# A change to a kernel

A Trainium2 kernel in raw Bass. Each change is traced through the code before it is run; then its result is given, and at the end why.

## The inputs

From the reference program:

~~~python
D_MODEL = 2048
BATCH = 1
SEQ = 256
DEPTH = 2
MIX_WIDTH = 2048
CONV_WIDTH = 1024
CONV_KERNEL = 31
MOBA_HEADS = 8
MOBA_HEAD_DIM = 128
MOBA_WIDTH = MOBA_HEADS * MOBA_HEAD_DIM
MOBA_BLOCK = 256
MOBA_TOPK = 3
MOBA_QCHUNK = 32
EVEN_IN = 3 * CONV_WIDTH + 4 * MOBA_WIDTH
DSA_HEADS = 16
DSA_HEAD_DIM = 128
DSA_WIDTH = DSA_HEADS * DSA_HEAD_DIM
Q_LORA = 512
KV_LORA = 256
IDX_HEADS = 16
IDX_DIM = 64
DSA_TOPK_MAX = 256
DSA_QCHUNK = 128
ODD_IN = Q_LORA + KV_LORA + IDX_DIM + IDX_HEADS + DSA_WIDTH
N_EVEN = (DEPTH + 1) // 2
N_ODD = DEPTH // 2
EPS = 1e-6
DEPTH_2 = 1
N_DN_HEADS = 8
DN_HEAD_DIM = 128
DN_WIDTH = N_DN_HEADS * DN_HEAD_DIM
N_FOURIER_GROUPS = 8
FOURIER_GROUP_DIM = 128
FOURIER_WIDTH = N_FOURIER_GROUPS * FOURIER_GROUP_DIM
CONV_WIDTH_2 = 5
CHUNK = 64
D_FF = 4 * D_MODEL
N_BRANCHES = 2
SPLIT_SIZES = (DN_WIDTH, DN_WIDTH, DN_WIDTH, DN_WIDTH, FOURIER_WIDTH, 4 * N_DN_HEADS, N_BRANCHES * D_MODEL)
IN_WIDTH = int(sum(SPLIT_SIZES))
def setup_inputs(seed=0):
    out = dict(first_inputs(seed))
    for name, value in second_inputs(seed + 1).items():
        if name != "x":
            out[name + "_2"] = value
    return out
def setup_inputs(seed=0):
    import zlib
    import numpy as np
    out = dict(_drawn_inputs(seed))
    spreads = {}
    factors = {'even_norm': 7.755,
     'even_b_glu': 8.0,
     'even_b_dw': 6.25,
     'even_conv_ln_g': 8.0,
     'even_conv_ln_b': 8.0,
     'even_b_pw': 7.255,
     'odd_norm': 4.294,
     'odd_q_norm': 5.846,
     'odd_kv_norm': 8.0,
     'odd_ik_ln_g': 5.805,
     'odd_ik_ln_b': 6.809,
     'g_mix_2': 4.341,
     'g_dn_head_2': 22.498,
     'g_mlp_2': 12.021,
     'g_final_2': 8.425}
    for name, (base, spread) in spreads.items():
        noise = np.random.default_rng([zlib.crc32(name.encode()), seed]).standard_normal(out[name].shape)
        drawn = base * np.exp(spread * noise) if base else spread * noise
        out[name] = jnp.asarray(drawn.astype(out[name].dtype))
    for name, factor in factors.items():
        out[name] = (out[name] * factor).astype(out[name].dtype)
    return out
~~~

## The kernel

This version passes the check below. Parts that the changes do not touch are left out, as marked.

~~~python
from contextlib import ExitStack
from itertools import count
import numpy as np
import concourse.bass as bass
from concourse import mybir
F32 = mybir.dt.float32
F32R = mybir.dt.float32r
BF16 = mybir.dt.bfloat16
ALU = mybir.AluOpType
ACT = mybir.ActivationFunctionType
AX = mybir.AxisListType
P = 128
# ... lines 13 to 33 left out
ROWS = {}
# ... lines 35 to 43 left out
N_ROWS = _rows()
N_PACKS = -(-N_ROWS // P)
ZB = 56
Z_AVAL, Z_AGT, Z_AGATE, Z_Q, Z_K, Z_V, Z_BGATE = (8 * n for n in range(7))
Z_OGATE, Z_IQ = 0, 40
# ... lines 49 to 75 left out
OPLAN = ((40, 42, 43, 44), (44, 46, 47, 48), (48, 50, 51, 52), (52, 54, 55, 56), (56, 58, 59, 60), (60, 62, 63, 64),
# ... lines 77 to 81 left out
BASE = 16
HALF = BASE // 2
# ... lines 84 to 88 left out
class Steps:
    def __init__(self, sem, names, first=0):
        self.sem = sem
        self.first = first
# ... lines 93 to 98 left out
    def done(self, r):
        return r * self.n + self.first
# ... lines 101 to 121 left out
PW, PW_G = UNIT0["even_w_pw"], GROUP0["even_w_pw"]
# ... lines 123 to 131 left out
def build(nc, t, out):
    ctx = ExitStack()
    with ctx:
        def sb(name, shape, dt=F32):
            return ctx.enter_context(nc.sbuf_tensor(name, shape, dt))
        def sem(name):
            return ctx.enter_context(nc.semaphore(name))
        opened = []
        def steps(name, names):
            return Steps(sem(name), names)
# ... lines 142 to 155 left out
        ident = sb("ident", [P, P])
        ones = sb("ones", [P, P])
        eps = sb("eps", [P, 1])
        one = sb("one", [P, 1])
# ... lines 160 to 166 left out
        opening = sb("opening", [P, 20])
        iw = sb("iw", [P, TT, IH])
        own5 = sb("own5", [P, 5, T])
        ikt = own5[:, 4, :]
# ... lines 171 to 177 stand in the diff
        sc_w = b[:, 0:2, :, :].rearrange("p a s n -> p (a s n)").rearrange("p (c h n) -> p c h n", c=DC, h=2)
        sc_feat = z[0:64, 52:54, :].rearrange("p a b -> p (a b)")
        lin_ps = ctx.enter_context(nc.psum_tensor("lin_ps", [P, 4, 512], F32))
        ps = ctx.enter_context(nc.psum_tensor("ps", [P, 4, 512], F32))
        raw_in = [sem(f"raw_in{s}") for s in range(SLOTS)]
        part_hi = steps("part_hi", [f"{u}{k}" for u, n in enumerate(PARTS) for k in range(n - 1)])
        part_lo = steps("part_lo", [f"{u}{k}" for u, n in enumerate(PARTS) for k in range(n - 1)])
# ... lines 185 to 195 left out
        gain_in = sem("gain_in")
        small_in = sem("small_in")
        table_in = sem("table_in")
# ... lines 199 to 208 stand in the diff
        nm_sq = from_one("nm_sq", [f"s{n}{q}" for n in range(NB) for q in range(TT)])
        nm_rt = from_one("nm_rt", ["root0", "root1"])
        nm_red = from_one("nm_red", ["red"])
# ... lines 212 to 216 left out
        mg_rs = steps("mg_rs", ["c1", "c2", "t0", "t1", "e1", "r1"])
# ... lines 218 to 245 left out
        at_mask = steps("at_mask", ["m0", "m1", "low0", "low1"])
# ... lines 247 to 254 left out
        ix_pe = steps("ix_pe", [f"idx{c}" for c in range(8)])
        ix_dve = steps("ix_dve", ["zero"] + [f"s{c}{k}{q}" for c in range(8) for k in range(2) for q in range(TT)])
        tk_dve = steps("tk_dve", ["fill"] + [f"{y}{r}{q}" for r in range(8) for y in ("max", "rep") for q in range(2)] + ["sel", "am0", "am1", "low0", "low1"])
# ... lines 258 to 264 stand in the diff
        fo_act = steps("fo_act", [f"ab{n}" for n in range(7)] + ["ab", "odd", "hi"])
        fo_zero = steps("fo_zero", ["neg", "zero"])
        fo_pe = steps("fo_pe", ["ab", "o"])
# ... lines 268 to 281 stand in the diff
        mx_hi = steps("mx_hi", ["hi"])
        ml_dve = rounds("ml_dve", ["sq", "hi", "lo"])
        gains = z[:, 0:8, :].rearrange("p a b -> p (a b)")
# ... lines 285 to 289 left out
        def late(r, c):
# ... lines 291 to 313 left out
        class Way:
            def __init__(self, w, two, both):
                self.w = w
                self.x_ps, self.y_ps = ps[:, 2 * w, :], ps[:, 2 * w + 1, :]
# ... lines 318 to 320 left out
                self.v_feat = two[2][:, 1, :]
                self.qk = four(two[2])
                self.decay = self.mm4 = four(two[3])
# ... lines 324 to 336 stand in the diff
                    + [scr[:, n, :].rearrange("p (a b) -> p a b", a=2) for n in range(4)],
                    scr[:, 0:2, :].rearrange("p a b -> p (a b)"))]
        BETA, GG, GC, EG, REM, ER, NEG, AA = range(8)
# ... lines 340 to 342 left out
        def pack(name, src, c0=0, w=P):
            r, done, rows = ROWS[name], 0, src.shape[0]
            while done < rows:
                k, at = divmod(r + done, P)
                n = min(rows - done, P - at)
                consts[min(k, 1)].append((pk[at:at + n, k * P + c0:k * P + c0 + w], src[done:done + n, :]))
# ... lines 349 to 361 left out
        def _(sp):
# ... lines 363 to 414 left out
            for k, names in enumerate((("dt_bias_fwd_2", "dt_bias_bwd_2"), ("a_log_fwd_2", "a_log_bwd_2"))):
                for d, name in enumerate(names):
                    sp.dma_start(dtb[:, k, d * HN:(d + 1) * HN],
                                 t[name].rearrange("(a n) -> a n", a=1).broadcast_to([P, HN])).then_inc(small_in, 16)
# ... lines 419 to 499 left out
        def _(pool):
# ... lines 501 to 528 left out
        def _(act):
# ... lines 530 to 596 left out
            def part(u, k):
# ... lines 598 to 631 left out
            act.wait_ge(op_dve.sem, op_dve.at("m1"))
# ... lines 633 to 640 left out
            def gates(i):
                act.wait_ge(group_free, 2 * i + 2)
                act.wait_ge(tp_ev, 1)
                for y in range(2):
                    gate, row = z[:, Z_AGT + 2 * i + y, :], ROWS["even_b_glu"] + 8 + 2 * i + y
# ... lines 646 to 655 left out
            act.wait_ge(ln_pe.sem, ln_pe.at("t2"))
            for c in range(8):
                part = ps[:, c // 2, (c % 2) * T:(c % 2 + 1) * T]
# ... lines 659 to 719 left out
            act.wait_ge(gt_pe.sem, gt_pe.at("rows"))
# ... lines 721 to 756 left out
            def silu(n, first, last):
                act.wait_ge(group_free, OG[f"gate{last}"] + 1)
                rows = z[:, Z_OGATE + 2 * first:Z_OGATE + 2 * last + 2, :]
# ... lines 760 to 763 left out
            for r in range(8):
                first, second, third, end = OPLAN[r]
# ... lines 766 to 816 left out
            for j in range(6, 32):
# ... lines 818 to 826 left out
                if j == 11:
                    for w in range(2):
                        act.wait_ge(da_dve[w].sem, da_dve[w].at("olo", HO // 2 - 1))
                    act.dma_start(gains, t["final_norm"].rearrange("(a n) -> a n", a=1).broadcast_to([P, D])).then_inc(gain_in, 16)
# ... lines 831 to 874 left out
            for g in range(FG):
# ... lines 876 to 878 left out
                if g == 0:
# ... lines 880 to 882 left out
                    act.wait_ge(fo_zero.sem, fo_zero.at("neg"))
                half = P // 2
                for q in range(TT):
                    row, own = z[:, 48 + q, :], ps[:, 2, q * P:(q + 1) * P]
                    for place, part, scale in ((row[:, 0:half + 1], own[:, 0:half + 1], r_pairs), (row[:, half + 1:P], own[:, half - 1:0:-1], r_pairs),
                                               (row[:, P + 1:P + half], own[:, half + 1:P], r_pairs),
                                               (row[:, P + half + 1:T], own[:, P - 1:half:-1], neg_pairs)):
                        nc.scalar.activation(place, part, ACT.Copy, scale=scale[:, q:q + 1]).then_inc(fo_act.sem, 1)
# ... lines 891 to 897 left out
                if g == 1:
                    act.wait_ge(sc_act.sem, sc_act.at("e"))
                    nc.scalar.activation(stat[:, 0:32], stat[:, 0:32], ACT.Ln, bias=one[:, 0:1]).then_inc(sc_act.sem, 1)
# ... lines 901 to 912 left out
                if g == 6:
                    act.wait_ge(sc_pe.sem, sc_pe.at("rows"))
                    nc.scalar.activation(scr[0:HN, 3, :], ps[0:HN, 0, :], ACT.Copy).then_inc(sc_act.sem, 1)
                    act.wait_ge(sc_act.sem, sc_act.at("rows"))
                    act.dma_start(gc_far, scr[0:HN, 3, :]).then_inc(gc_out, 16)
            for p in range(PAIRS):
                def fill(*ns):
                    for n in ns:
                        u = FILL + 28 * p + n
                        hi(u, u % SLOTS)
                def from_pe(w, name):
                    act.wait_ge(dn_pe[w.w].sem, dn_pe[w.w].at(name, p))
                def from_dve(w, name):
                    act.wait_ge(dn_dve[w.w].sem, dn_dve[w.w].at(name, p))
                def silus(w):
                    own = dn_act[w.w]
                    from_dve(w, f"cv1{NT - 1}")
                    nc.scalar.activation(w.feat.rearrange("p a n -> p (a n)"), w.x_ps, ACT.Silu).then_inc(own.sem, 1)
# ... lines 931 to 944 left out
                def betas(w):
                    own, h = dn_act[w.w], 2 * p + w.w
                    from_dve(w, "rn")
# ... lines 948 to 954 left out
                def decays(w):
                    from_dve(w, "dmin")
                    nc.scalar.activation(w.decay.rearrange("p a n -> p (a n)"), w.y_ps, ACT.Exp).then_inc(dn_act[w.w].sem, 1)
# ... lines 958 to 970 stand in the diff
                def level(w, name):
                    from_pe(w, name)
                    nc.scalar.activation(w.x.rearrange("p a n -> p (a n)"), w.x_ps, ACT.Copy).then_inc(dn_act[w.w].sem, 1)
                def states(w):
                    from_pe(w, "s")
                    nc.scalar.activation(w.x[:, 0:2, :].rearrange("p a n -> p (a n)"), w.y_ps[:, 0:T], ACT.Copy).then_inc(dn_act[w.w].sem, 1)
                def from_state(w):
                    from_pe(w, "qs")
# ... lines 979 to 991 left out
                def upper(w):
                    from_dve(w, "ot")
                    nc.scalar.activation(b[:, 2 * p + w.w, 0, :], w.x_ps[:, 0:T], ACT.Copy).then_inc(dn_act[w.w].sem, 1)
                one_way, other = ways
# ... lines 996 to 1007 left out
                fill(5, 6)
                silus(other)
                fill(7)
                norms(one_way)
                fill(8)
                norms(other)
                decays(one_way)
                betas(one_way)
                fill(9)
# ... lines 1017 to 1030 stand in the diff
                    if p == PAIRS - 1 and n < 19:
                        act.wait_ge(group_free, FILL_G + 24)
                        gate = z[:, 8 * (n - 15):8 * (n - 15) + 6, :]
                        nc.scalar.activation(gate, gate, ACT.Sigmoid).then_inc(mx_act.sem, 1)
                fill(21)
                for l in (4, 5, 6):
                    for w in ways:
                        level(w, f"x{l}")
                    fill(18 + l)
                for w in ways:
# ... lines 1041 to 1055 left out
            def mixed(i):
# ... lines 1057 to 1062 left out
                nc.scalar.activation(a[:, bass.ds(i * 2, 2), 0, :], lin_ps[:, bank:bank + 2, T:2 * T], ACT.Copy).then_inc(mx_hi.sem, 1)
# ... lines 1064 to 1070 left out
            act.dma_start(gains, t["g_final_2"].rearrange("(a n) -> a n", a=1).broadcast_to([P, D])).then_inc(gain_in, 16)
# ... lines 1072 to 1087 left out
        def _(dve):
            nc.vector.memset(ones[:], 1.0).then_inc(bld, 1)
            nc.vector.memset(eps[:], EPS).then_inc(bld, 1)
            nc.vector.memset(one[:], 1.0).then_inc(bld, 1)
# ... lines 1092 to 1096 left out
            def rest_of(r):
# ... lines 1098 to 1101 left out
                dve.wait_ge(nm_red.sem, nm_red.at("red", r))
# ... lines 1103 to 1171 left out
            nc.vector.tensor_reduce(stat[:, 26:27], sq_sum[:, 0:NB], AX.X, ALU.add).then_inc(own, 1)
# ... lines 1173 to 1180 left out
            dve.wait_ge(op_pe.sem, op_pe.at("rows"))
            nc.vector.tensor_copy(by_row[:], ps[:, 0, T:2 * T]).then_inc(own, 1)
            dve.wait_ge(own, at("rows"))
            def even_out(g):
# ... lines 1185 to 1190 left out
                else:
                    both = lin_ps[:, bank:bank + 2, :].rearrange("p m (s n) -> p m s n", s=2)
# ... lines 1193 to 1232 left out
                    dve.wait_ge(ln_pe.sem, ln_pe.at("t1"))
# ... lines 1234 to 1256 left out
            def e_scores(r, w):
                own, step = at_dve[w].sem, at_dve[w].at
# ... lines 1259 to 1278 left out
            def pw_gate(g):
                dve.wait_ge(unit_used, PW + 2 * g + 2)
                dve.wait_ge(ev_act.sem, ev_act.at("agate"))
                for m in range(2):
                    c = 2 * g + m
                    part = lin_ps[:, 2 * ((PW_G + g) % 2) + m, 0:T]
# ... lines 1285 to 1291 left out
            both = lambda step, r: [step(r, w) for w in range(2)]
# ... lines 1293 to 1320 left out
            def gate_out(n):
                dve.wait_ge(unit_used, OU[f"gate{n}"] + 4)
                dve.wait_ge(gt_act.sem, gt_act.at("rows"))
                bank = 2 * (OG[f"gate{n}"] % 2)
                both = lin_ps[:, bank:bank + 2, :].rearrange("p m (s n) -> p m s n", s=2)
# ... lines 1326 to 1396 left out
            def index(c):
                dve.wait_ge(ix_act.sem, ix_act.at(f"relu{c}"))
                for k in range(2):
                    for q in range(TT):
                        part = ps[:, 2 * (c % 2) + k, 0:P] if q == 0 else ps[:, 2 * (c % 2) + k, P:3 * P]
                        sums_ = score[:, q, 0:P] if q == 0 else score[:, q, :]
                        if c == 0 and k == 0:
                            nc.vector.tensor_scalar(sums_, part, iw[:, q, 0:1], None, ALU.mult).then_inc(ix_dve.sem, 1)
# ... lines 1405 to 1447 left out
            def head_scores(r, w):
                da, step = da_dve[w].sem, da_dve[w].at
# ... lines 1450 to 1453 left out
                dve.wait_ge(da, step("mask", r))
                nc.vector.tensor_reduce(stat[:, 8 * w + 2:8 * w + 4], o_s[w], AX.X, ALU.min).then_inc(da, 1)
# ... lines 1456 to 1497 left out
            def rests():
# ... lines 1499 to 1503 left out
                dve.wait_ge(nm_red.sem, nm_red.at("red", 2))
# ... lines 1505 to 1522 left out
            mk, done = mk_dve.sem, mk_dve.at
# ... lines 1524 to 1527 left out
            def four_out(g):
                dve.wait_ge(unit_used, IN2 + 4 * g + 4)
                nc.vector.tensor_reduce(z[:, Z_F + 2 * g:Z_F + 2 * g + 2, :], halves((IN2_G + g) % 2), AX.X, ALU.add).then_inc(group_free, 1)
            nc.vector.tensor_tensor(in_block, lmask[:, 0], lmask[:, 1], ALU.add).then_inc(mk, 1)
            four_out(0)
            dve.wait_ge(hs_pe.sem, hs_pe.at("rows"))
            nc.vector.tensor_copy(by_row[:], ps[:, 0, 0:T]).then_inc(hs_dve.sem, 1)
            dve.wait_ge(mk, done("a"))
            nc.vector.tensor_tensor(in_block, in_block, lmask[:, 2], ALU.add).then_inc(mk, 1)
            dve.wait_ge(mk, done("b"))
            nc.vector.tensor_tensor(in_block, in_block, lmask[:, 3], ALU.add).then_inc(mk, 1)
            four_out(1)
# ... lines 1540 to 1547 stand in the diff
            dve.wait_ge(mk, done("pick0"))
            nc.vector.tensor_tensor(pick, pick, ident[0:64, 32:64], ALU.add).then_inc(mk, 1)
            four_out(3)
            soft = stat[:, 0:32]
            dve.wait_ge(sc_pe.sem, sc_pe.at("feat"))
            dve.wait_ge(hs_dve.sem, hs_dve.at("rows"))
            nc.vector.tensor_tensor(sc_feat.rearrange("p (s n) -> p s n", s=2), ps[0:64, 0, :].rearrange("p (s n) -> p s n", s=2),
                                    by_row[0:64, :].unsqueeze(1).broadcast_to([64, 2, T]), ALU.mult).then_inc(sc_dve.sem, 1)
# ... lines 1556 to 1562 left out
            dve.wait_ge(sc_dve.sem, sc_dve.at("neg"))
# ... lines 1564 to 1575 left out
            def group_out(k):
# ... lines 1577 to 1579 left out
                rows, place = by_row[:].unsqueeze(1).broadcast_to([P, 2, T]), z[:, r:r + 2, :]
                nc.vector.tensor_tensor(place, lower, rows, ALU.mult).then_inc(gs_dve.sem, 1)
                nc.vector.tensor_tensor(upper, upper, rows, ALU.mult).then_inc(gs_dve.sem, 1)
# ... lines 1583 to 1603 left out
            for p in range(PAIRS):
                def from_pe(w, name):
                    dve.wait_ge(dn_pe[w.w].sem, dn_pe[w.w].at(name, p))
                def from_act(w, name):
                    dve.wait_ge(dn_act[w.w].sem, dn_act[w.w].at(name, p))
                def after(w, name):
                    dve.wait_ge(dn_dve[w.w].sem, dn_dve[w.w].at(name, p))
# ... lines 1611 to 1616 left out
                def conv(w):
                    own, h = dn_dve[w.w].sem, 2 * p + w.w
                    if p:
                        dve.wait_ge(own, dn_dve[w.w].at("lo", p - 1))
# ... lines 1621 to 1630 left out
                def scales(w):
                    own = dn_dve[w.w].sem
                    from_act(w, "n3")
                    nc.vector.tensor_copy(w.tok[:, 0:2, :], four1(w.x_ps)[:, 2:4, :]).then_inc(own, 1)
                    from_act(w, "root")
                    nc.vector.reciprocal(w.norm[:, 6:8], w.norm[:, 4:6]).then_inc(own, 1)
                def log_decay(w):
                    own, y = dn_dve[w.w].sem, four1(w.y_ps)
# ... lines 1639 to 1644 left out
                def blocks_of(w):
                    own, x, y = dn_dve[w.w].sem, four1(w.x_ps), four1(w.y_ps)
                    from_act(w, "exp")
                    from_act(w, "be")
                    from_pe(w, "gram")
                    for n in range(4):
                        nc.vector.scalar_tensor_tensor(out=y[:, n, :], in0=x[:, n % 2, :], scalar=col(BETA, n // 2, n % 2, w),
                                                       in1=w.decay[:, n, :], op0=ALU.mult, op1=ALU.mult).then_inc(own, 1)
                    after(w, "m3")
                    nc.vector.tensor_tensor(dc(w.x), dc(y), in_block.unsqueeze(2).broadcast_to([P, 2, 2, P]), ALU.mult).then_inc(own, 1)
# ... lines 1655 to 1692 stand in the diff
                    from_pe(w, "tu4")
                    blocks = w.xy_ps.rearrange("p (m n) -> p m n", m=8)
                    for rows in (slice(32 * n, 32 * n + 32) for n in range(4)):
                        nc.vector.tensor_tensor(w.tu[rows, :, rows], w.tu[rows, :, rows], blocks[rows, :, rows], ALU.subtract).then_inc(dn_dve[w.w].sem, 1)
                def level5(w):
                    from_pe(w, "tu5")
                    blocks = w.xy_ps.rearrange("p (m n) -> p m n", m=8)
                    for n in range(4):
                        rows, cols = slice(32 * n, 32 * n + 32), slice(32 * (n ^ 1), 32 * (n ^ 1) + 32)
                        if n % 2 == 0:
                            part, upd = w.tu[rows, 2:6, cols], blocks[rows, 2:6, cols]
                        else:
                            part, upd = (v.rearrange("p (a c) n -> p a c n", c=2)[rows, 0:4:3, :, cols] for v in (w.tu, blocks))
                        nc.vector.tensor_tensor(part, part, upd, ALU.subtract).then_inc(dn_dve[w.w].sem, 1)
                def level6(w):
                    from_pe(w, "tu6")
                    for d in range(2):
                        rows, cols = slice(64 * d, 64 * d + 64), slice(64 - 64 * d, P - 64 * d)
                        part = w.u[rows, 2 * d:2 * d + 2, cols]
                        nc.vector.tensor_tensor(part, part, four1(w.y_ps)[rows, 2 * d:2 * d + 2, cols], ALU.subtract).then_inc(dn_dve[w.w].sem, 1)
                def first_values(w):
                    own, x = dn_dve[w.w].sem, four1(w.x_ps)
# ... lines 1715 to 1719 left out
                def rests(w):
                    from_pe(w, "ks")
                    for d in range(2):
                        nc.vector.scalar_tensor_tensor(out=w.r[:, d, :], in0=four1(w.x_ps)[:, d, :], scalar=col(NEG, d, 1 - d, w),
                                                       in1=w.tok[:, 2 + 1 - d, :], op0=ALU.mult, op1=ALU.add).then_inc(dn_dve[w.w].sem, 1)
                def second_values(w):
                    from_pe(w, "y2")
                    for d in range(2):
                        nc.vector.tensor_scalar(w.v_new[:, 2 * d + 1 - d, :], four1(w.x_ps)[:, d, :], col(BETA, d, 1 - d, w), None,
                                                ALU.mult).then_inc(dn_dve[w.w].sem, 1)
                def sums(w):
# ... lines 1731 to 1733 left out
                    nc.vector.tensor_tensor(y, y, w.x[:, 2:4, :], ALU.add).then_inc(dn_dve[w.w].sem, 1)
                def normed_out(w):
                    own = dn_dve[w.w].sem
# ... lines 1737 to 1741 left out
                def gated(w):
                    from_pe(w, "ot")
                    dve.wait_ge(dz_act.sem, dz_act.at("silu", p))
                    nc.vector.scalar_tensor_tensor(out=w.x_ps[:, 0:T], in0=w.x_ps[:, 0:T],
                                                   scalar=vec[:, ROWS["g_dn_head_2"]:ROWS["g_dn_head_2"] + 1],
                                                   in1=z[:, Z_DZ + 2 * p + w.w, :], op0=ALU.mult, op1=ALU.mult).then_inc(dn_dve[w.w].sem, 1)
                def lower(w):
                    from_act(w, "hi")
                    bh = b[:, 2 * p + w.w, :, :]
                    nc.vector.tensor_tensor(bh[:, 1, :], w.x_ps[:, 0:T], bh[:, 0, :].bitcast(F32), ALU.subtract).then_inc(dn_dve[w.w].sem, 1)
                if p == 0:
                    dve.wait_ge(mk, done("pick"))
# ... lines 1754 to 1756 left out
                conv(ways[0])
                if p:
                    group_out(7 * p - 1)
                conv(ways[1])
                group_out(7 * p)
                for w in ways:
                    scales(w)
# ... lines 1764 to 1772 stand in the diff
                    for w in ways:
                        step(w)
                group_out(7 * p + 3)
                for w in ways:
                    level4(w)
                group_out(7 * p + 4)
                for step in (level5, level6, first_values, rests, second_values):
                    for w in ways:
                        step(w)
                group_out(7 * p + 5)
                for step in (sums, normed_out, gated, lower):
# ... lines 1784 to 1787 left out
            def mixed(i):
                for k in range(2):
# ... lines 1790 to 1793 left out
                    both = [lin_ps[:, 2 * n:2 * n + 2, :].rearrange("p m (s n) -> p m s n", s=2) for n in (GROUP0["mix"] % 2, 1 - GROUP0["mix"] % 2)]
                    fr, part = both[1][:, :, 1, :], scr[:, 2 + k].rearrange("p (m n) -> p m n", m=2)
                    twice = lambda v: v.unsqueeze(2).broadcast_to([P, 2, 2, T])
                    nc.vector.tensor_tensor(both[0], both[0], twice(g_up), ALU.mult).then_inc(own, 1)
                    dve.wait_ge(own, at("dng", r))
                    nc.vector.tensor_reduce(up, halves(GROUP0["mix"] % 2), AX.X, ALU.add).then_inc(group_free, 1)
                    dve.wait_ge(unit_used, i * 8 + (UNIT0["mix"] + 4 * k + 4))
                    nc.vector.tensor_tensor(both[1], both[1], twice(g_fr), ALU.mult).then_inc(own, 1)
                    dve.wait_ge(own, at("frg", r))
                    dve.wait_ge(group_free, i * 4 + (GROUP0["mix"] + 2 * k + 1))
                    nc.vector.tensor_tensor(part, both[1][:, :, 0, :], up, ALU.add).then_inc(own, 1)
                    dve.wait_ge(own, at("both", r))
                    nc.vector.tensor_tensor(fr, fr, part, ALU.add).then_inc(own, 1)
# ... lines 1807 to 1810 left out
            dve.wait_ge(dn_dve[1].sem, dn_dve[1].at("lo", PAIRS - 1))
            with dve.Fori(0, 3) as i:
                mixed(i)
            dve.wait_ge(mx_act.sem, mx_act.at("late"))
# ... lines 1815 to 1819 left out
            for ph in range(4):
                g0 = GROUP0["mlp"] + 12 * ph
                with dve.Fori(0, 4) as i:
                    for k in range(2):
# ... lines 1824 to 1828 left out
                        if k == 0:
                            dve.wait_ge(ml_dve.sem, ml_dve.done(r))
                        nc.vector.tensor_reduce(tmp, halves((g0 + k) % 2), AX.X, ALU.add).then_inc(group_free, 1)
# ... lines 1832 to 1854 left out
        def _(pe):
            def vectors(first, n, bank):
                for k in range(first, first + n):
                    rows = min(P, N_ROWS - k * P)
# ... lines 1859 to 1894 left out
            def product(u, g, parity, q, n, slot, src, k0, wait, free, ks=range(UK)):
# ... lines 1896 to 1998 left out
                        pe.wait_ge(op_dve.sem, op_dve.at("rn"))
# ... lines 2000 to 2119 left out
            pe.wait_ge(gt_act.sem, gt_act.at("rows"))
# ... lines 2121 to 2201 left out
            def scores(r):
                for w in range(2):
                    h = 2 * r + w
                    qk = (h // 4) % 2
# ... lines 2206 to 2231 left out
            for r, (n, gate) in enumerate(((1, None), (2, None), (None, (4, 0, 2, 3, 4)), (3, None), (None, (5, 0, 2, 3, 4)),
# ... lines 2233 to 2242 left out
                else:
                    which, q0, q1, q2, q3 = gate
# ... lines 2245 to 2259 left out
            for g in range(4):
# ... lines 2261 to 2268 left out
                if g == 1:
                    pe.wait_ge(hs_dve.sem, hs_dve.at("rows"))
# ... lines 2271 to 2282 left out
            pe.wait_ge(mk_dve.sem, mk_dve.at("pick"))
# ... lines 2284 to 2319 left out
            blk = lambda v, n: v[:, n * P:(n + 1) * P]
            for p in range(PAIRS):
                at = count(2 * 28 * p)
                def fill(n):
                    for k in range(n):
                        unit, half = divmod(next(at), 2)
                        fill_unit(16 + unit, range(half * UK // 2, (half + 1) * UK // 2))
                def from_act(w, name):
                    pe.wait_ge(dn_act[w.w].sem, dn_act[w.w].at(name, p))
                def from_dve(w, name):
                    pe.wait_ge(dn_dve[w.w].sem, dn_dve[w.w].at(name, p))
                def to_tokens(w):
                    from_act(w, "sv")
                    for n in range(4):
                        nc.tensor.transpose(blk(w.x_ps, n), blk(w.feat[:, n // 2, :], n % 2), ident[:])
                    for c in range(TT):
                        m = nc.tensor.transpose(blk(w.y_ps, c), blk(w.v_feat, c), ident[:])
                    m.then_inc(dn_pe[w.w].sem, 1)
                def grams(w):
                    from_act(w, "n3")
                    from_dve(w, "ks")
                    for y in (1, 0):
                        for c in range(TT):
# ... lines 2343 to 2348 stand in the diff
                    if l == 6:
                        return [(halves[n // 2], halves[1 - n // 2])]
                    return [(part(k), part(k if l == 4 else k ^ 1)) for k in (range(4) if l == 4 else range(n // 2, 4, 2))]
                def turns(l):
                    return (0, 2, 1, 3) if l == 6 else range(4)
                def level(l, ready):
                    for w in ways:
                        from_dve(w, ready)
                        for n in turns(l):
                            for k, o in squares(l, n):
                                m = nc.tensor.matmul(w.x_ps[o, P * n + k.start:P * n + k.stop], (w.mm4 if l == 4 else w.m)[k, n, o], w.t[k, n, k],
                                                     start=True, stop=True)
                        m.then_inc(dn_pe[w.w].sem, 1)
                    fill(1)
                    for w in ways:
# ... lines 2364 to 2370 left out
                        m.then_inc(dn_pe[w.w].sem, 1)
                def first_solve(w):
# ... lines 2373 to 2375 left out
                    m.then_inc(dn_pe[w.w].sem, 1)
                def states(w):
# ... lines 2378 to 2380 left out
                    m.then_inc(dn_pe[w.w].sem, 1)
                def from_state(w):
                    from_act(w, "s")
                    from_dve(w, "v11")
                    for y, bank in ((1, w.x_ps), (0, w.y_ps)):
                        for d in range(2):
                            m = nc.tensor.matmul(blk(bank, d), blk(w.feat[:, y, :], 1 - d), w.x[:, d, :], start=True, stop=True)
                        m.then_inc(dn_pe[w.w].sem, 1)
                def second_solve(w):
# ... lines 2390 to 2392 left out
                    m.then_inc(dn_pe[w.w].sem, 1)
                def outputs(w):
# ... lines 2395 to 2399 left out
                    m.then_inc(dn_pe[w.w].sem, 1)
                def outputs_turned(w):
                    from_dve(w, "on")
                    for c in range(TT):
                        m = nc.tensor.transpose(blk(w.x_ps, c), w.u[:, c, :], ident[:])
                    m.then_inc(dn_pe[w.w].sem, 1)
                one_way, other = ways
                fill(7 if p else 8)
                to_tokens(one_way)
                fill(4 if p else 3)
                to_tokens(other)
# ... lines 2411 to 2417 stand in the diff
                for step in (first_solve, states, from_state, second_solve):
                    for w in ways:
                        step(w)
                    fill(1)
                for w in ways:
                    outputs(w)
                fill(4)
                for w in ways:
                    outputs_turned(w)
                fill(2)
            u0, g0 = UNIT0["mix"], GROUP0["mix"]
            for w in range(2):
                pe.wait_ge(dn_dve[w].sem, dn_dve[w].at("lo", PAIRS - 1))
# ... lines 2431 to 2446 left out
def _tables():
# ... lines 2448 to 2455 left out
    for level in range(LEVELS):
        w = 2 ** level
        same = (i[:, None] // (2 * w)) == (i[None, :] // (2 * w))
# ... lines 2459 to 2486 left out
~~~

## The check

Each version is built for the chip and then run in the instruction-level simulator with its race detector on. The run must end, and the outputs must be finite and agree with the reference within bounds. A version can fail by a data race, a semaphore race, a deadlock, NaN or inf, wrong values, a read of memory that it has not written, or a refusal by the build. The simulator fills memory that was never written with NaN and refuses most reads of bytes that still belong to an earlier tile.

## Change 1, to the kernel above

~~~diff
--- before.py
+++ after.py
@@ -171,7 +171,9 @@
         own = own5[:].rearrange("p a b -> p (a b)")
         lmask = own[:, 0:640].bitcast(BF16).rearrange("p (l d i) -> p l d i", l=5, d=2)
         in_block = own[:, 640:768].bitcast(BF16).rearrange("p (d i) -> p d i", d=2)
+        same = own[:, 768:896]
         nth = own[:, 896:912]
+        either, late_row, early_row = own[:, 920:928], own[:, 928:929], own[:, 929:930]
         which = own[:, 912:920]
         pick = own[0:64, 256:288]
         scw = z[:, 50:52, :].rearrange("p a b -> p (a b)")
@@ -199,10 +201,7 @@
         out_done = sem("out_done")
         gc_out = sem("gc_out")
         gc_in = [sem(f"gc_in{w}") for w in range(2)]
-        co_out = [sem(f"co_out{w}") for w in range(2)]
-        co_in = [sem(f"co_in{w}") for w in range(2)]
         gc_far = nc.dram_tensor("gc_far", (HN, 4 * P), F32, kind="Internal").ap()
-        co_far = [nc.dram_tensor(f"co_far{w}", (P, 4 * BASE), F32, kind="Internal").ap() for w in range(2)]
         bld = sem("bld")
         tp_pe = sem("tp_pe")
         tp_ev = sem("tp_ev")
@@ -258,7 +257,7 @@
         da_act = [steps(f"da_act{w}", ["p0", "p1", "n0", "n1", "ohi"]) for w in range(2)]
         da_pe = [steps(f"da_pe{w}", ["s", "pt", "o"]) for w in range(2)]
         da_dve = [steps(f"da_dve{w}", ["mask", "least", "rsum", "ptc", "gate", "olo"]) for w in range(2)]
-        mk_dve = steps("mk_dve", ["a", "b", "c", "neg", "nth", "which", "pick0", "pick"])
+        mk_dve = steps("mk_dve", ["a", "b", "c", "s", "same", "neg", "nth", "either", "late", "early", "which", "pick0", "pick"])
         sc_pe = steps("sc_pe", ["feat", "scal", "cum", "rows"])
         sc_act = steps("sc_act", ["whi", "ea", "b0", "b1", "e", "ln", "eg", "er", "rows"])
         sc_dve = steps("sc_dve", ["wlo", "feat", "a0", "a1", "neg", "abs", "pos", "sp", "nea", "g0", "g1", "gc", "rem", "ne"])
@@ -268,14 +267,14 @@
         fo_dve = steps("fo_dve", ["sum", "diff", "lo"])
         dz_act = steps("dz_act", ["silu"])
         dn_dve = [steps(f"dn_dve{w}", [f"cv{y}{k}" for k in range(NT) for y in range(3)]
-                        + ["ks", "rn", "dsub0", "dsub1", "dsub2", "dsub3", "dmin", "m0", "m1", "m2", "m3", "blk", "red", "dl", "qk", "mm4", "one"]
-                        + [y for n in range(1, BASE) for y in (f"pr{n}", f"su{n}")] + ["ex", "tt0", "tt1"]
+                        + ["ks", "rn", "dsub0", "dsub1", "dsub2", "dsub3", "dmin", "m0", "m1", "m2", "m3", "blk", "red", "t0", "t1", "t2", "t3", "pl0", "pl1", "pl2", "qk", "mm4", "one0", "one1", "x0"]
+                        + [y for n in range(1, BASE) for y in (f"pr{n}", f"su{n}")] + ["ex0", "ex1", "tt0", "tt1"]
                         + [f"l{l}{n}" for l in (4, 5) for n in range(4)] + ["u60", "u61", "vd0", "vd1", "v10", "v11", "ra", "rb", "v20", "v21",
                                                           "o", "orn", "on", "ot", "lo"]) for w in range(2)]
         dn_act = [steps(f"dn_act{w}", ["sqk", "sv", "n0", "n1", "n2", "n3", "root", "vt0", "vt"]
                         + (["r2", "be0", "be", "qe", "exp"] if w else ["exp", "r2", "be0", "be", "qe"]) + ["mc", "x4", "x5", "x6",
                                        "s", "qs0", "qs1", "os0", "os1", "oroot0", "oroot", "hi"]) for w in range(2)]
-        dn_pe = [steps(f"dn_pe{w}", ["tr1", "gram", "x4", "tu4", "x5", "tu5", "x6", "tu6",
+        dn_pe = [steps(f"dn_pe{w}", ["tr1", "gram", "mb", "x4", "tu4", "x5", "tu5", "x6", "tu6",
                                      "y1", "s", "ks", "qs", "y2", "o", "ot"]) for w in range(2)]
         mx_act = steps("mx_act", ["sig0", "sig1", "sig2", "sig3", "late"])
         mx_dve = steps("mx_dve", ["dng", "frg", "both", "sum"])
@@ -324,13 +323,16 @@
                 self.r = self.decay
                 self.tu = both.rearrange("p (m n) -> p m n", m=8)
                 self.rhs = both
-                self.coef = both
+                self.placed = both[:, 0:4 * HALF * (BASE - 1)].rearrange("p (n r j) -> p n r j", n=4, r=HALF)
+                self.coef = self.x_ps[:, 0:4 * HALF * (BASE - 1)].rearrange("p (n r j) -> p n r j", n=4, r=HALF)
                 self.t, self.u = self.tu[:, 0:4, :], self.tu[:, 4:8, :]
                 self.v_dec = self.t
                 self.m = self.v_new = four(two[6])
                 self.x = four(two[7])
-                self.sums, self.inv, self.prod = (self.x_ps[:, 64 * k:64 * k + 64].rearrange("p (n i) -> p n i", n=4) for k in range(3))
-                self.rows = own[:, 64 * w:64 * w + 64].rearrange("p (n i) -> p n i", n=4)
+                self.sums = self.x_ps[:, 0:4 * BASE].rearrange("p (n i) -> p n i", n=4)
+                self.ends = self.x_ps[:, 4 * BASE:4 * BASE + 4 * (HALF - 1)].rearrange("p (n i) -> p n i", n=4)
+                self.inv, self.prod = (own[:, 128 * k + 64 * w:128 * k + 64 * w + 64].rearrange("p (n i) -> p n i", n=4) for k in range(2))
+                self.part = own[:, 288 + 32 * w:288 + 32 * w + 4 * (HALF - 1)].rearrange("p (n i) -> p n i", n=4)
                 self.norm = stat[:, 32 + 8 * w:40 + 8 * w]
         ways = [Way(0, [z[:, 40 + 2 * n:42 + 2 * n, :] for n in range(8)], z[:, 48:52, :].rearrange("p a b -> p (a b)")),
                 Way(1, [z[:, 32 + 2 * n:34 + 2 * n, :] for n in range(4)]
@@ -958,13 +960,6 @@
                 def decay_rows(w, k):
                     act.dma_start(w.x.rearrange("p a n -> p (a n)"),
                                   gc_far[2 * k + w.w:2 * k + w.w + 1, :].broadcast_to([P, 4 * P])).then_inc(gc_in[w.w], 16)
-                def coefs_out(w):
-                    from_dve(w, "dl")
-                    act.dma_start(co_far[w.w], w.rows.rearrange("p n i -> p (n i)")).then_inc(co_out[w.w], 16)
-                def coefs_in(w):
-                    act.wait_ge(co_out[w.w], 16 * (p + 1))
-                    act.dma_start(w.coef, co_far[w.w].rearrange("(b o) f -> b (o f)", o=BASE).unsqueeze(1)
-                                  .broadcast_to([P // BASE, BASE, 4 * BASE * BASE])).then_inc(co_in[w.w], 16)
                 def keep_m(w):
                     from_dve(w, "mm4")
                     nc.scalar.activation(w.m.rearrange("p a n -> p (a n)"), w.y_ps, ACT.Copy).then_inc(dn_act[w.w].sem, 1)
@@ -1017,14 +1012,9 @@
                 betas(other)
                 decays(other)
                 fill(10, 11)
-                coefs_out(one_way)
-                fill(12)
-                coefs_out(other)
-                fill(13)
-                coefs_in(one_way)
+                fill(12, 13)
                 keep_m(one_way)
                 keep_m(other)
-                coefs_in(other)
                 fill(14)
                 for n in range(15, 21):
                     fill(n)
@@ -1540,8 +1530,15 @@
             dve.wait_ge(hs_pe.sem, hs_pe.at("pairs"))
             nc.vector.tensor_copy(r_pairs, ps[:, 1, 0:TT]).then_inc(hs_dve.sem, 1)
             dve.wait_ge(mk, done("c"))
+            nc.vector.tensor_tensor(same, in_block[:, 0], in_block[:, 1], ALU.add).then_inc(mk, 1)
+            dve.wait_ge(mk, done("s"))
+            nc.vector.tensor_tensor(same, same, ident[:], ALU.add).then_inc(mk, 1)
             nc.vector.tensor_scalar(in_block, in_block, -1.0, None, ALU.mult).then_inc(mk, 1)
             nc.vector.tensor_reduce(nth, ident[:].rearrange("p (b i) -> p i b", i=BASE), AX.X, ALU.add).then_inc(mk, 1)
+            dve.wait_ge(mk, done("nth"))
+            nc.vector.tensor_tensor(either, nth[:, HALF:BASE], nth[:, HALF - 1::-1], ALU.add).then_inc(mk, 1)
+            nc.vector.tensor_reduce(late_row, nth[:, HALF:BASE], AX.X, ALU.add).then_inc(mk, 1)
+            nc.vector.tensor_reduce(early_row, nth[:, 0:HALF], AX.X, ALU.add).then_inc(mk, 1)
             four_out(2)
             nc.vector.tensor_reduce(which, ident[:].rearrange("p (b i) -> p b i", i=BASE), AX.X, ALU.add).then_inc(mk, 1)
             nc.vector.tensor_scalar(pick, ident[0:64, 0:32], 1.0, None, ALU.mult).then_inc(mk, 1)
@@ -1655,38 +1652,54 @@
                     after(w, "blk")
                     nc.vector.tensor_reduce(w.sums, w.x.rearrange("p n (b i) -> p n i b", i=BASE), AX.X, ALU.add).then_inc(own, 1)
                     after(w, "red")
-                    nc.vector.tensor_tensor(w.rows, w.sums, nth.unsqueeze(1).broadcast_to([P, 4, BASE]), ALU.add).then_inc(own, 1)
+                    halves_of = ((slice(0, 2), w.sums[:, 0:2, HALF - 1:0:-1], early_row, w.sums[:, 0:2, HALF + 1:BASE], late_row),
+                                 (slice(2, 4), w.sums[:, 2:4, HALF:BASE - 1], late_row, w.sums[:, 2:4, HALF - 2::-1], early_row))
+                    for ns, first, mark, _, _ in halves_of:
+                        nc.vector.tensor_scalar(w.part[:, ns, :], first, mark, None, ALU.mult).then_inc(own, 1)
+                    for k, (ns, _, _, second, mark) in enumerate(halves_of):
+                        after(w, f"t{k}")
+                        nc.vector.scalar_tensor_tensor(out=w.ends[:, ns, :], in0=second, scalar=mark, in1=w.part[:, ns, :], op0=ALU.mult, op1=ALU.add).then_inc(own, 1)
+                    wide = [P, 2, HALF, HALF]
+                    for d, part, row in ((0, w.sums[:, 0:2, BASE - 1:HALF - 1:-1], nth[:, HALF - 1::-1]), (1, w.sums[:, 2:4, 0:HALF], nth[:, HALF:BASE])):
+                        nc.vector.tensor_tensor(w.placed[:, 2 * d:2 * d + 2, :, 0:HALF], part.unsqueeze(2).broadcast_to(wide),
+                                                row.unsqueeze(2).unsqueeze(1).broadcast_to(wide), ALU.mult).then_inc(own, 1)
+                    after(w, "t3")
+                    wide = [P, 4, HALF, HALF - 1]
+                    nc.vector.tensor_tensor(w.placed[:, :, :, HALF:BASE - 1], w.ends.unsqueeze(2).broadcast_to(wide),
+                                            either.unsqueeze(2).unsqueeze(1).broadcast_to(wide), ALU.mult).then_inc(own, 1)
                 def masked(w):
                     own, y = dn_dve[w.w].sem, four1(w.y_ps)
                     nc.vector.tensor_tensor(dc(w.qk), two(w.x_ps[:, T:2 * T]), dc(w.decay), ALU.mult).then_inc(own, 1)
                     after(w, "qk")
                     nc.vector.tensor_tensor(dc(w.mm4), dc(y), lmask[:, 4].unsqueeze(2).broadcast_to([P, 2, 2, P]), ALU.mult).then_inc(own, 1)
-                    nc.vector.tensor_reduce(w.inv, nth.unsqueeze(1).broadcast_to([P, 4, BASE]).unsqueeze(3), AX.X, ALU.add).then_inc(own, 1)
-                def window(v, first, step, n):
-                    return bass.AP(v.tensor, v.offset + first, [list(v.ap[0]), [step, 2], [BASE, 2], [1, n]])
+                def units_of(w):
+                    own = dn_dve[w.w].sem
+                    for d, row in ((0, nth[:, BASE - 1::-1]), (1, nth)):
+                        nc.vector.tensor_reduce(w.prod[:, 2 * d:2 * d + 2, :], row.unsqueeze(1).broadcast_to([P, 2, BASE]).unsqueeze(3),
+                                                AX.X, ALU.add).then_inc(own, 1)
+                    after(w, "one1")
+                    nc.vector.tensor_reduce(w.inv[:, :, 0:1], w.prod[:, :, 0:1].unsqueeze(3), AX.X, ALU.add).then_inc(own, 1)
                 def substitutions():
                     for w in ways:
-                        dve.wait_ge(co_in[w.w], 16 * (p + 1))
+                        from_pe(w, "mb")
                     for n in range(1, BASE):
-                        far = BASE - 1 - n
                         for w in ways:
-                            after(w, f"su{n - 1}" if n > 1 else "one")
-                            nc.vector.tensor_tensor(window(w.prod, 0, 2 * BASE, n + 1),
-                                                    window(w.coef, far * (4 * BASE + 1), 4 * BASE * n + 2 * BASE - far * (4 * BASE + 1), n + 1),
-                                                    window(w.inv, far, 2 * BASE - far, n + 1), ALU.mult).then_inc(dn_dve[w.w].sem, 1)
+                            after(w, f"su{n - 1}" if n > 1 else "x0")
+                            coef = w.coef[:, :, n - HALF, 0:n] if n >= HALF else w.coef[:, :, HALF - 1 - n, BASE - 2:BASE - 2 - n:-1]
+                            nc.vector.tensor_tensor(w.prod[:, :, 0:n], coef, w.inv[:, :, 0:n], ALU.mult).then_inc(dn_dve[w.w].sem, 1)
                         for w in ways:
                             after(w, f"pr{n}")
-                            nc.vector.tensor_reduce(window(w.inv, far, 2 * BASE - far + n, 1), window(w.prod, 0, 2 * BASE, n + 1),
-                                                    AX.X, ALU.add).then_inc(dn_dve[w.w].sem, 1)
+                            nc.vector.tensor_reduce(w.inv[:, :, n:n + 1], w.prod[:, :, 0:n + 1], AX.X, ALU.add).then_inc(dn_dve[w.w].sem, 1)
                 def inverses(w):
                     own = dn_dve[w.w].sem
                     after(w, f"su{BASE - 1}")
-                    wide = [P, 4, P // BASE, BASE]
-                    nc.vector.tensor_tensor(w.t.rearrange("p c (b i) -> p c b i", i=BASE), w.inv.unsqueeze(2).broadcast_to(wide),
-                                            which.unsqueeze(2).unsqueeze(1).broadcast_to(wide), ALU.mult).then_inc(own, 1)
+                    wide = [P, 2, P // BASE, BASE]
+                    for d, solved in ((0, w.inv[:, 0:2, ::-1]), (1, w.inv[:, 2:4, :])):
+                        nc.vector.tensor_tensor(w.t[:, 2 * d:2 * d + 2, :].rearrange("p c (b i) -> p c b i", i=BASE), solved.unsqueeze(2).broadcast_to(wide),
+                                                which.unsqueeze(2).unsqueeze(1).broadcast_to(wide), ALU.mult).then_inc(own, 1)
                 def turned(w):
-                    after(w, "ex")
                     for d in range(2):
+                        after(w, f"ex{d}")
                         nc.vector.transpose(w.u[:, 2 * d:2 * d + 2, :].rearrange("p c n -> p (c n)"),
                                             w.t[:, 2 * d:2 * d + 2, :].rearrange("p c n -> p (c n)")).then_inc(dn_dve[w.w].sem, 1)
                 def level4(w):
@@ -1764,9 +1777,10 @@
                     log_decay(w)
                 for w in ways:
                     blocks_of(w)
+                    masked(w)
                 group_out(7 * p + 1)
                 for w in ways:
-                    masked(w)
+                    units_of(w)
                 group_out(7 * p + 2)
                 substitutions()
                 for step in (inverses, turned):
@@ -2343,6 +2357,10 @@
                             m = nc.tensor.matmul(blk(w.x_ps, 2 * (1 - y) + c), blk(w.feat[:, 1, :], c), blk(w.feat[:, y, :], c),
                                                  start=True, stop=True)
                     m.then_inc(dn_pe[w.w].sem, 1)
+                def spread(w):
+                    from_dve(w, "qk")
+                    nc.tensor.matmul(w.x_ps[:, 0:4 * HALF * (BASE - 1)], same, w.placed.rearrange("p n r j -> p (n r j)"),
+                                     start=True, stop=True).then_inc(dn_pe[w.w].sem, 1)
                 def squares(l, n):
                     halves = slice(0, 64), slice(64, P)
                     part = lambda k: slice(32 * k, 32 * k + 32)
@@ -2411,7 +2429,10 @@
                 fill(3)
                 grams(one_way)
                 grams(other)
-                fill(24)
+                fill(9)
+                spread(one_way)
+                spread(other)
+                fill(15)
                 for l, ready, n in ((4, "tt1", 2), (5, "l43", 2), (6, "l53", 1)):
                     level(l, ready)
                     fill(n)
~~~

### Trace

1. The hunks in order.
 - Views of `own`: `same` 768:896, `either` 920:928, `late_row` 928, `early_row` 929.
 - Semaphores `co_out`, `co_in` and DRAM `co_far` are removed.
 - Step lists: `mk_dve` gains s, same, either, late, early; `dn_dve` drops dl, one and ex, and gains t0-t3, pl0-pl2, one0, one1, x0, ex0, ex1; `dn_pe` gains mb.
 - Way views: `placed` is `both[:, 0:480]`, `coef` is `x_ps[:, 0:480]`, `sums` x_ps 0:64, `ends` x_ps 64:92; `inv` and `prod` move to `own` 0:256, `part` to `own` 288+32w.
 - ACT: `coefs_out` and `coefs_in` go, fills 12 and 13 merge.
 - DVE: table building, `blocks_of`, `units_of`, `substitutions`, `inverses`, `turned`; `masked` moves next to `blocks_of`.
 - PE: `spread` is new; `fill(24)` becomes 9, two spreads, 15.

2. Do the new columns of `own` overlap live data? `lmask` takes 0:640, 128 columns per level: level 0 at 0:128, 1 at 128:256, 2 at 256:384, 3 at 384:512, 4 at 512:640. `in_block` is 640:768, `nth` 896:912, `which` 912:920. `inv` is 0:64 and 64:128, `prod` 128:192 and 192:256, `part` 288:316 and 320:348; `pick` is 256:288. Only level 4 is read in the pair loop's printed lines, and levels 0 to 3 were read at steps a, b, c, each completed through `done("c")`. No overlap. `same`, `either`, `late_row` and `early_row` lie below `ikt` at 1024. Any DSA-phase users of these columns are in left-out lines.

3. The mk chain. Issue order: a, b, c, s, same, neg, nth, either, late, early, which, pick0, pick, equal to the list. `same` waits s before adding `ident`; neg overwrites `in_block` after s has completed, so its reader is finished. `either` and the two row marks wait `done("nth")`. PE waits `mk_dve.at("pick")` ahead of the pair loop, and DVE waits the same at p == 0, so every table is complete before use.

4. dn_dve counts. Issue per way: blk, red, two `tensor_scalar` (t0, t1), two `scalar_tensor_tensor` (t2, t3), pl0, pl1, pl2, qk, mm4, then in `units_of` two reduces (one0, one1) and x0, fifteen pr/su pairs, ex0, ex1, tt0, tt1. The list has the same order. PE per way: tr1, gram, mb, x4. Both match.

5. Shapes. 4·8·15 = 480 columns, within 512, so one bank. `sums[:, 0:2, 7:0:-1]` has 7 entries, `9:16` 7, `8:15` 7, `6::-1` 7; `part` and `ends` hold 7. `15:7:-1` has 8. Broadcasts [P,2,8,8] and [P,4,8,7] use three free dimensions, like the old [P,4,8,16]. Each VectorE instruction has at most one PSUM tensor input: t2/t3 read `sums` in PSUM and `part` in SBUF; pl ops read PSUM plus `nth` or `either`; pr reads `coef` in PSUM and `inv` in SBUF. That meets the limit of one PSUM tensor input which the Trainium skill gives on its PSUM page. Negative steps are ordinary element steps, as in the printed `own[:, half - 1:0:-1]`.

6. Are the values the same? The old recurrence for d=1 at step n multiplied row n, columns 0..n, with `inv` 0..n; for d=0 it used row 15-n, columns 15-n..15. The new form stores d=0 reversed, so index k means row 15-k, and `prod` starts as the unit vector, reversed for d=0.
 - n=15: `coef[:, :, 7, 0:15]`. For d=1, columns 0:8 come from `nth[:, 8:16]`, row 15; columns 8:15 from `ends`, where late rows hold sums 8..14. Correct. For d=0, row `nth[:, 7-7]` = 0, columns 15..8 then early sums 7..1. Correct.
 - n=8: r=0, columns 0:8 only. For d=1 row 8, entries 0..7; for d=0 row 7, entries 15..8.
 - n=7: r=0, columns 14 down to 8. For d=1 index i is column 14-i, k=6-i, holding sums[6-k] = i of early row 7. For d=0, k=6-i holds sums[9+k] = 15-i of late row 8. Correct.
 - n=1: r=6, column 14, d=1: k=6, sums[0] of row 1. Correct.

7. Do the two rows sharing a slot collide in `same`'s sum? In slot r, row 8+r (d=1) has nonzero columns only below 8+r, and row 7-r fills j from 8+r to 14, because the triangle is strict. Mirrored for d=0. The sum over the 16-block therefore adds one value and zeros, and `same` = both triangles plus identity, taken before neg, is symmetric and all ones in the block.

8. First and last trips of the recurrence: x0 sets `inv[0]` = `prod[0]`; at n=1 pr1 overwrites `prod[0]` only, and su1 adds `prod[0:2]`, with `prod[1]` still the unit entry. At n=15, `prod[15]` is untouched until su15 reads it. Each pr waits the previous su and each su its pr. `inverses` flips `inv[:, 0:2, ::-1]` back and multiplies by `which` per block, as before.

9. Is x_ps safe across engines? `sums` overwrites gram columns 0:64 after m3, `ends` 64:92 likewise; qk reads 256:512. `spread` waits `from_dve(w, "qk")`; VectorE is FIFO and the count includes pl2, so sums, ends and qk reads have completed before the matmul writes the bank. Afterwards DVE's mm4 and ACT's `keep_m` touch the y bank, 2w+1, while spread writes 2w. DVE reads `coef` only after `from_pe(w, "mb")`, attached to the matmul. Level 4 overwrites x_ps after tt1, later than su15. No bank conflict.

10. Is `both` free for `placed` so early? The old DMA wrote it later. The last pair's t, u and rhs readers precede `lo`, which `conv` awaits. On p == 0, z rows 48:50 held Fourier rows read by PE; `from_pe(w, "gram")` precedes pl0, and TensorE matmuls complete in program order. The ACT producers precede exp. `inverses` rewrites `t` after mb, so spread has read `placed`. All 480 columns are written: 0:8 by pl0/pl1, 8:15 by pl2.

11. Can PE's new wait close a cycle? Before spread PE has done 14 + 9 = 23 half units, with 8 per group. Group 7p+2 starts at half 16 and needs group_out(7p), issued before `scales`. Group 7p+3 starts at 24, after spread. DVE issues qk of both ways before group_out(7p+1), and its prerequisites, ACT's exp and be, precede `fill(10, 11)`. group_out(7p+2) needs 24 halves, reached with the first half unit of `fill(15)`, which does not depend on DVE beyond qk, and group_out(7p+1) needs only 16. ACT's `keep_m` waits mm4, issued next to qk. The chain is acyclic, and 9+15 keeps the unit count.

12. Forecast: no fault found. The riskiest access is the matmul `spread` writing x_ps columns 0:480 over `sums`, `ends` and the q-k gram; `from_dve(w, "qk")` with the moved `masked` closes it. The remaining doubt sits in left-out users of `own` and of the renamed steps. The version should pass.

Verdict before the run: it passes the check (chance of passing: 84 in 100).

### Result

The version passed the check. It also gave the right result on a Trainium2 chip.

## Why change 1 passed

A near version failed with a data race:

~~~text
PsumBankConflict: PSUM bank conflict (core 0): DVE READ(ps) and the earlier PE WRITE(ps) both use PSUM bank 4, partitions 0-31, and nothing orders them: the earlier instruction is PE instruction #4876 and engine DVE is only synchronized with PE instructions through #4835.
Prior Instruction I-13749 :  PE Matmult wait:S[dn_dve0]>=35 out=[dt.float32@ps_set:[[2048, 128], [1, 480]]] in=[dt.float32@z_set+12288:[[14336, 128], [1, 480]], dt.float32@own5_set+768:[[1280, 128], [1, 128]]] start_tensor_calc=True stop_tensor_calc=True tile_size=(128, 128) tile_position=(0, 0)  update:S[dn_pe0]++1
[cut]
~~~

From that version to this one:

~~~diff
--- before.py
+++ after.py
@@ -1778,7 +1778,6 @@
                 for w in ways:
                     blocks_of(w)
+                    masked(w)
                 group_out(7 * p + 1)
-                for w in ways:
-                    masked(w)
                 for w in ways:
                     units_of(w)
@@ -2360,5 +2359,5 @@
                     m.then_inc(dn_pe[w.w].sem, 1)
                 def spread(w):
-                    from_dve(w, "pl2")
+                    from_dve(w, "qk")
                     nc.tensor.matmul(w.x_ps[:, 0:4 * HALF * (BASE - 1)], same, w.placed.rearrange("p n r j -> p (n r j)"),
                                      start=True, stop=True).then_inc(dn_pe[w.w].sem, 1)
@@ -2431,8 +2430,8 @@
                 grams(one_way)
                 grams(other)
-                fill(7)
+                fill(9)
                 spread(one_way)
                 spread(other)
-                fill(17)
+                fill(15)
                 for l, ready, n in ((4, "tt1", 2), (5, "l43", 2), (6, "l53", 1)):
                     level(l, ready)
~~~

The risk is `spread`, which writes columns 0:480 of `w.x_ps`, one PSUM bank that VectorE still uses for `w.sums`, `w.ends` and the q-k gram at columns 256:512. `masked` reads that gram in `nc.vector.tensor_tensor(dc(w.qk), two(w.x_ps[:, T:2 * T]), ...)`. In this version `spread` opens with `from_dve(w, "qk")`, so the matmul starts after that read and the earlier reads counted before it. `mb` then orders the `coef` readers.

The near version waited on `pl2`. Its message shows the matmul with `S[dn_dve0]>=35`. Five `cv` triples (15) plus the 20 steps from `ks` to `pl2` make 35, so `qk` is 36. Output columns 480, `z_set+12288` (row 48) and `own5_set+768` identify `spread` of way 0. Bank 4 is `ps[:, 0]`, after the four banks of `lin_ps`. The printed part of the message does not name the reader. It is the `qk` read: no other DVE read of that bank is printed between `pl2` and the `mb` wait, and the wait that passed counts exactly that one step more.

The rule comes from the message and the Trainium skill's PSUM page: two engines on one bank and quadrant need ordering. Moving `masked` before `group_out(7 * p + 1)` brings `qk` forward, so PE's wait does not depend on that group.

The trace in hindsight. The forecast was right. Step 9 decided it: it put `qk` at columns 256:512 under the 480-column matmul and closed the access with `from_dve(w, "qk")`. Step 11 covered the cost of that later wait: 14 + 9 = 23 half units before `spread`, against 16 for `group_out(7p+1)`. 

Step 2 left the users of `own` in the attention phase to left-out lines. Step 7 relied on the strict triangles of `lmask`, whose tables are left out. Step 11's counts for `group_out` rest on left-out waits. The pass settles those doubts for the simulator, and the correct result on the chip is reported separately.

To carry over. When a matmul is added that writes a PSUM bank which VectorE still reads, list every read of the whole bank and check that the matmul's wait counts the last of them, not only the step that produced its operand. Then check that the later wait closes no cycle.
